# A change to a kernel

A Trainium2 kernel in raw Bass. Each change is traced through the code before it is run; then its result is given, and at the end why.

## The inputs

From the reference program:

~~~python
D_MODEL = 1024
BATCH = 1
SEQ = 1024
DEPTH = 1
HGRN_HEADS = 4
HGRN_DK = 128
HGRN_DV = 128
HGRN_WIDTH = HGRN_HEADS * HGRN_DK
CHUNK = 64
ATTN_HEADS = 8
ATTN_KV_HEADS = 2
ATTN_GROUP = ATTN_HEADS // ATTN_KV_HEADS
ATTN_HD = 64
ATTN_WIDTH = ATTN_HEADS * ATTN_HD
KV_WIDTH = ATTN_KV_HEADS * ATTN_HD
WINDOW = 128
BLOCK = 128
MIX_WIDTH = HGRN_HEADS * HGRN_DV + ATTN_WIDTH
PROJ_WIDTH = 4 * HGRN_WIDTH + ATTN_WIDTH + 2 * KV_WIDTH
SPLITS = [HGRN_WIDTH, 2 * HGRN_WIDTH, 3 * HGRN_WIDTH, 4 * HGRN_WIDTH,
          4 * HGRN_WIDTH + ATTN_WIDTH, 4 * HGRN_WIDTH + ATTN_WIDTH + KV_WIDTH]
D_FF = -(-8 * D_MODEL // (3 * 256)) * 256
EPS = 1e-6
NEG_INF = -1e30
kernel_name = "hymba_hgrn2_swa_sink_block"
_drawn_inputs = setup_inputs
def setup_inputs(seed: int = 0) -> dict:
    key = jax.random.key(seed)
    ks = jax.random.split(key, 14)
    f32 = jnp.float32
    nrm = lambda k, shape, scale: jax.random.normal(k, shape, f32) * scale
    return {
        "x": jax.random.normal(ks[0], (BATCH, SEQ, D_MODEL), f32),
        "norm1_gain": 1.0 + nrm(ks[1], (DEPTH, D_MODEL), 0.02),
        "w_in": nrm(ks[2], (DEPTH, D_MODEL, PROJ_WIDTH), D_MODEL ** -0.5),
        "hgrn_lb_logits": nrm(ks[3], (DEPTH + 1, HGRN_WIDTH), 0.5),
        "hgrn_out_gain": 1.0 + nrm(ks[4], (DEPTH, HGRN_DV), 0.02),
        "q_norm_gain": 1.0 + nrm(ks[5], (DEPTH, ATTN_HD), 0.02),
        "k_norm_gain": 1.0 + nrm(ks[6], (DEPTH, ATTN_HD), 0.02),
        "attn_sinks": nrm(ks[7], (DEPTH, ATTN_HEADS), 0.5),
        "w_out": nrm(ks[8], (DEPTH, MIX_WIDTH, D_MODEL), MIX_WIDTH ** -0.5),
        "norm2_gain": 1.0 + nrm(ks[9], (DEPTH, D_MODEL), 0.02),
        "w_ffn_gate": nrm(ks[10], (DEPTH, D_MODEL, D_FF), D_MODEL ** -0.5),
        "w_ffn_up": nrm(ks[11], (DEPTH, D_MODEL, D_FF), D_MODEL ** -0.5),
        "w_ffn_down": nrm(ks[12], (DEPTH, D_FF, D_MODEL), D_FF ** -0.5),
    }
def setup_inputs(seed=0):
    import zlib
    import numpy as np
    out = dict(_drawn_inputs(seed))
    spreads = {}
    factors = {'norm1_gain': 4.031,
     'hgrn_out_gain': 6.507,
     'q_norm_gain': 8.0,
     'k_norm_gain': 8.0,
     'attn_sinks': 64.0,
     'norm2_gain': 12.306}
    for name, (base, spread) in spreads.items():
        noise = np.random.default_rng([zlib.crc32(name.encode()), seed]).standard_normal(out[name].shape)
        drawn = base * np.exp(spread * noise) if base else spread * noise
        out[name] = __import__('jax').numpy.asarray(drawn.astype(out[name].dtype))
    for name, factor in factors.items():
        out[name] = (out[name] * factor).astype(out[name].dtype)
    return out
~~~

## The kernel

This version passes the check below. Parts that the changes do not touch are left out, as marked.

~~~python
from contextlib import ExitStack
import concourse.bass as bass
from concourse import mybir
ALU = mybir.AluOpType
ACT = mybir.ActivationFunctionType
AX = mybir.AxisListType
F32 = mybir.dt.float32
F32R = mybir.dt.float32r
BF16 = mybir.dt.bfloat16
I8 = mybir.dt.int8
P = 128
D = 1024
T = 1024
KT = D // P
HALF = 512
NH = 4
NC = T // P
HD = 64
AH, KVH = 8, 2
GRP = AH // KVH
VW = (NH * P + KVH * HD) // 2
F = 2816
FT = F // P
# ... lines 24 to 30 left out
V_FIRST = 5
# ... lines 32 to 37 left out
def schedule():
    def proj(tiles):
        return [("P", 2 * u + half, part) for u in tiles for half in range(2) for part in range(4)]
# ... lines 41 to 52 left out
    def mix(dense, steps, lead=0):
# ... lines 54 to 74 left out
    order = [("W", 0), ("WL", 0), ("W", 1), ("WL", 1)]
# ... lines 76 to 82 left out
    steps = []
    for i in range(units + LAG + 1):
        steps.append([s for s in (("PV", i - LAG - 1), ("TR", i - LAG), ("SN", i - 2), ("SC", i), ("SE", i - 1))
                      if 0 <= s[1] < units])
    order += mix(take(14), steps[:units]) + mix(take(4), steps[units:units + LAG])
    order += [("H1", 0)]
    steps = [steps[units + LAG], [("HK", 0)], [("HQ", 0)], [("HS", 0)], [("H2", 0)], [("LV", 0, 0)],
             [("HD", 0)], [("LX", 0, 0), ("KT", 0)], [("KE", 0), ("LV", 0, 1), ("LV", 0, 2)]]
    order += mix(take(8 + H0_EXTRA), steps)
    for h in range(NH):
        last = h == NH - 1
        steps = []
# ... lines 95 to 98 left out
        steps[0] = [("LX", h, 1), ("LV", h, 3)] + steps[0]
# ... lines 100 to 104 left out
        if last:
            steps[5] += [("MS", 6), ("ML", 6)]
            order += mix(take(n_p + 32 - taken[0]), steps)
            order += [("XW", 0)]
            steps = [[("OC", h, c)] for c in range(NC)]
            steps += [[("NS", 1)], [("NM", 1), ("NL", 1)], [("NX", 1)], [("NH", 1), ("NY", 1)]]
            steps[4] += [("NS", 0)]
# ... lines 112 to 119 stand in the diff
                for step in mix(take(n_p - taken[0]), steps[:6]):
                    order += [step]
                    if step[:2] == ("P", 2 * N_PROJ - 1):
                        order += [("MS", step[2])] + ([("ML", step[2] - 1)] if step[2] else [])
                order += [("ML", 3)] + mix(take(TAIL), steps[6:])
            else:
                order += mix(take(24 * (h + 2) - taken[0]), steps)
            order += [step for _, step in due if step[0] == "W"] + [("H1", h + 1)]
# ... lines 128 to 134 left out
            steps[6] += [("HD", h + 1)]
            steps[8] += [("LX", h + 1, 0), ("KT", h + 1)]
            steps += [[("KE", h + 1), ("LV", h + 1, 1), ("LV", h + 1, 2)]]
            if h == NH - 2:
                steps[5] += [("MS", 4)]
                steps[6] += [("ML", 4), ("MS", 5)]
                steps[7] += [("ML", 5)]
# ... lines 142 to 151 stand in the diff
    with ctx:
        used = {}
        def at(name, kb, shape, dt=F32):
            return nc.alloc_sbuf_tensor_at(name, shape, dt, offset=16640 + int(kb * KB))
# ... lines 156 to 164 left out
        S = at("S", 5.5, [P, 2, P])
# ... lines 166 to 172 left out
        sink, nsink = small[:, 52:60], small[:, 60:68]
# ... lines 174 to 177 left out
        nmax, rsum, esink, den, rden = (smax[:, 12 * i:12 * i + 12] for i in range(5))
# ... lines 179 to 199 left out
        kqhi = at("kqhi", 147, [P, 5, T], F32R)
        kqn = [at(f"kqn{i}", kb, [P, T]) for i, kb in enumerate((199, 107, 111, 115, 119))]
        kqlo = [at(f"kqlo{i}", kb, [P, T], F32R) for i, kb in enumerate((199, 107, 111, 115, 119))]
# ... lines 203 to 205 left out
        pT = at("pT", 179, [P, 2, GRP * P])
# ... lines 207 to 212 left out
        A = at("A", 175, [P, T])
# ... lines 214 to 231 left out
        g0raw, u0raw = at("g0raw", 39, [P, D]), at("u0raw", 43, [P, D])
        g0lo, u0lo = at("g0lo", 39, [P, D], F32R), at("u0lo", 43, [P, D], F32R)
        g0hi, u0hi = at("g0hi", 47, [P, D], F32R), at("u0hi", 51, [P, D], F32R)
        graw = [at(f"graw{i}", kb, [P, D]) for i, kb in enumerate((187, 179))]
# ... lines 236 to 238 left out
        uraw = [at(f"uraw{i}", kb, [P, D]) for i, kb in enumerate((191, 7))]
        ahi, alo = at("a22hi", 175, [P, HALF], F32R), at("a22lo", 177, [P, HALF], F32R)
        s12 = [at(f"s12raw{i}", kb, [P, D]) for i, kb in enumerate((171, 199))]
        s12lo = [at(f"s12lo{i}", kb, [P, D], F32R) for i, kb in enumerate((171, 199))]
        s12hi = [at(f"s12hi{i}", kb, [P, D], F32R) for i, kb in enumerate((151, 167))]
        s34 = at("s34raw", 155, [P, D])
        s34hi, s34lo = at("s34hi", 159, [P, D], F32R), at("s34lo", 163, [P, D], F32R)
        sg1, sg2, p5s, upg = (at(name, kb, [P, HALF])
# ... lines 247 to 271 stand in the diff
        ps = ctx.enter_context(nc.psum_tensor("ps", [P, 8, HALF], F32))
# ... lines 273 to 277 left out
        s_whi, s_wlo = sem("unit_hi"), sem("unit_lo")
# ... lines 279 to 290 left out
        s_scm, s_masked, s_amx, s_anm, s_asn = (sem("scores"), sem("scores_masked"), sem("row_max"),
# ... lines 292 to 294 left out
        s_pv, s_attev = sem("att_out"), sem("att_out_evac")
# ... lines 296 to 304 left out
        s_hst = [sem(f"h{x}_stored") for x in range(2)]
        s_nsq, s_nacc, s_nss, s_nln, s_nrs = (sem("n2_square"), sem("n2_added"), sem("n2_sum"), sem("n2_ln"),
                                              sem("n2_rstd"))
        s_un = sem("u2_tile")
        s_w0 = [sem("gate0_or_down_w0_in"), sem("up0_or_down_w1_in")]
        s_w0hi, s_w0lo = sem("group0_hi"), sem("group0_lo")
        s_b12hi, s_b12lo = sem("b12_hi"), sem("b12_lo")
        s_first = sem("group0_product")
        s_t1, s_t2, s_t3, s_t4 = sem("t1"), sem("t2"), sem("t3"), sem("t4")
        s_ohi, s_olo = sem("operand_hi"), sem("operand_lo")
        s_graw = [sem(f"gate_w{i}_in") for i in range(2)]
        s_uraw = [sem(f"up_w{i}_in") for i in range(2)]
        s_sum = sem("weight_sums")
        s_ghi, s_glo, s_12hi, s_12lo = sem("gate_w_hi"), sem("gate_w_lo"), sem("s12_hi"), sem("s12_lo")
        s_34hi, s_34lo, s_22hi, s_22lo = sem("s34_hi"), sem("s34_lo"), sem("a22_hi"), sem("a22_lo")
        s_prod = sem("product")
        s_seedb, s_seedc, s_p5s = sem("p1_in_b"), sem("p1p6_in_c"), sem("p5_kept")
        s_sg1, s_sg2, s_c12, s_c22 = sem("silu_t1"), sem("silu_t2"), sem("gate_t2"), sem("up_t2")
        s_hid1, s_hid2 = sem("hidden_t1"), sem("hidden_t2")
        s_tsum, s_hidout = sem("hidden_sums"), sem("hidden_stored")
# ... lines 325 to 328 left out
        s_asum, s_ahi, s_alo = sem("down_w_sums"), sem("down_w_hi"), sem("down_w_lo")
# ... lines 330 to 333 left out
        order = schedule()
        N_CONST = 6
        def nk(i):
            return P if i < 2 else 2 * P
# ... lines 338 to 345 left out
        GROUPS = FT
        LAST = GROUPS - 1
# ... lines 348 to 353 left out
        done = {pg: i + 1 for i, pg in enumerate(products)}
# ... lines 355 to 374 left out
        def _(sp):
# ... lines 376 to 424 left out
            def unit_in(j, i):
                a, b = PIECE[i]
                sp.dma_start(ubraw[j % 3][i][:, :, :], hidD[j, :, a:b, :]).then_inc(s_ub[j % 3][i], 16)
            def weights_in(s, a, b):
                for i, j in enumerate(stage_pairs(s)):
                    sp.dma_start(araw[s % 2][i][:, a:b, :], wd[j, :, s % 2, a:b, :])\
                        .then_inc((s_a3 if a == 0 else s_a1)[s % 2], 16)
            def residual_in(q):
                for t in range(4):
                    m = 4 * (q // 2) + q % 2 + 2 * (t // 2)
                    sp.dma_start(yacc[q][:, t, :], hD[t % 2, m, :, :]).then_inc(s_yin[q], 16)
            for g in range(1, GROUPS):
                if g + 2 < GROUPS:
                    b, n = up_buffer(g + 2)
# ... lines 439 to 472 stand in the diff
                n = 2 * s - 3
                unit = 3 <= s < STAGES - 1
                if unit:
                    if s == STAGES - 2:
                        sp.wait_ge(s_hidout, 16 * (GROUPS // 2))
                    sp.wait_ge(s_dprod, ddone[5, n])
                    unit_in(s, 0)
# ... lines 480 to 505 left out
        def _(pool):
# ... lines 507 to 564 left out
            for step in order:
# ... lines 566 to 571 left out
                elif step[0] == "SN":
                    i = step[1]
                    r, n_keys = i % 3, nk(i)
# ... lines 575 to 593 left out
                elif step[0] == "LV":
# ... lines 595 to 604 left out
                    nc.gpsimd.tensor_tensor(DD[lv % 2][:, :].rearrange("p (b l) -> p b l", l=2 * L), b4, mid,
                                            ALU.subtract).then_inc(s_lvs, 1)
                elif step[0] == "XS":
                    weight_sums(step[1])
            def hidden_2(g):
# ... lines 610 to 619 stand in the diff
                n = 4 * (g // 2)
                pool.wait_ge(s_hid1, g + 1)
# ... lines 622 to 627 stand in the diff
                    nc.gpsimd.tensor_tensor(t2_, b22, t1_, ALU.subtract).then_inc(s_tsum, 1)
                    pool.wait_ge(s_tsum, n + 3)
                    nc.gpsimd.tensor_tensor(t4_, b21, t2_, ALU.subtract).then_inc(s_tsum, 1)
            def down_sums(s):
                b, prs = s % 2, stage_pairs(s)
                loads = 16 * sum(len(stage_pairs(i)) for i in range(b, s + 1, 2))
                if s >= 2:
                    pool.wait_ge(s_dprod, ddone[7, 2 * s - 3])
                elif s == 1:
# ... lines 637 to 644 stand in the diff
                    nc.gpsimd.tensor_tensor(m[:, 0, :], r[:, 0, :], r[:, 1, :], ALU.subtract).then_inc(s_asum, 1)
                n = 2 * a_base(s) + len(prs)
                pool.wait_ge(s_asum, n)
                pool.wait_ge(s_a1[b], 8 * N_UNITS + loads)
                for i in range(len(prs)):
                    r = araw[b][i]
                    nc.gpsimd.tensor_tensor(r[:, 1, :], r[:, 1, :], r[:, 3, :], ALU.add).then_inc(s_asum, 1)
                n += len(prs)
                pool.wait_ge(s_asum, n)
                for i in range(len(prs)):
                    r, m = araw[b][i], asum[b][i]
                    nc.gpsimd.tensor_tensor(m[:, 1, :], r[:, 1, :], r[:, 0, :], ALU.subtract).then_inc(s_asum, 1)
                n += len(prs)
                pool.wait_ge(s_asum, n)
                for i in range(len(prs)):
                    r, m = araw[b][i], asum[b][i]
                    nc.gpsimd.tensor_tensor(m[:, 2, :], r[:, 2, :], m[:, 1, :], ALU.subtract).then_inc(s_asum, 1)
            def fold_p5(q):
                n = N - 8 + q
                pool.wait_ge(s_dadd, dadded["C22", n])
                nc.gpsimd.tensor_tensor(yacc[q][:, 1, :], yacc[q][:, 1, :], p5acc[q][:, :], ALU.add).then_inc(s_fold, 1)
                nc.gpsimd.tensor_tensor(yacc[q][:, 3, :], yacc[q][:, 3, :], p5acc[q][:, :], ALU.add).then_inc(s_fold, 1)
            for x in range(2):
                for i, m in enumerate((0, 2, 4)):
                    pool.wait_ge(s_nsq, 8 * x + m + 2)
                    nc.gpsimd.tensor_tensor(nsq[x][m][:, :], nsq[x][m][:, :], nsq[x][m + 1][:, :], ALU.add)\
# ... lines 671 to 673 left out
            hidden_sums(0)
# ... lines 675 to 686 stand in the diff
                    fold_p5(2 * (s - STAGES + 2))
                    fold_p5(2 * (s - STAGES + 2) + 1)
        @block.scalar
        def _(act):
# ... lines 691 to 745 left out
            for step in order:
# ... lines 747 to 895 left out
                elif kind == "NH":
# ... lines 897 to 900 left out
                    nc.scalar.activation(mhi3[:, t], rec[:, NH - 1, t], ACT.Copy).then_inc(s_mhi, 1)
                elif kind == "XH":
                    act.wait_ge(s_w0[0], 16)
                    nc.scalar.activation(g0hi[:, :], g0raw[:, :], ACT.Copy).then_inc(s_w0hi, 1)
                    act.wait_ge(s_w0[1], 16)
                    nc.scalar.activation(u0hi[:, :], u0raw[:, :], ACT.Copy).then_inc(s_w0hi, 1)
                elif kind == "O" and step[1] >= 32:
                    m, x2 = out_tile(step[1])
                    act.wait_ge(s_oadd, step[1] + 1)
# ... lines 910 to 919 stand in the diff
                    operand_hi(k // 4, k % 4, k % 4 + 1, h[:, 0, k, :])
            def b12_hi(k):
                act.wait_ge(s_un, KT + k + 1)
                nc.scalar.activation(b12hi[:, k, :], h[:, 1, k, :], ACT.Copy).then_inc(s_b12hi, 1)
            def seed_b(g):
                a, b, c, e = banks(g)
                act.wait_ge(s_prod, done[1, g])
                if g >= 2:
                    act.wait_ge(s_hid1, g - 1)
# ... lines 929 to 931 left out
            def seed_c(g):
                a, b, c, e = banks(g)
                act.wait_ge(s_prod, done[6, g])
                if g == 2:
                    act.wait_ge(s_sg2, 1)
                elif g > 2:
                    act.wait_ge(s_c12, g - 2)
                nc.scalar.activation(ps[:, c, :], ps[:, b, :], ACT.Copy).then_inc(s_seedc, 1)
# ... lines 940 to 959 left out
            def unit_hi(j, i):
                act.wait_ge(s_ub[j % 3][i], 32 + 16 * (j // 3 + 1))
                if j == 0 and i == 0:
                    act.wait_ge(s_prod, done[5, LAST])
# ... lines 964 to 970 stand in the diff
                act.wait_ge(s_asum, 2 * a_base(s) + 2 * n)
                if s == 1:
# ... lines 973 to 983 stand in the diff
                if n >= 2:
                    act.wait_ge(s_dadd, dadded["C21", n - 2])
                else:
                    act.wait_ge(s_hid1, LAST + n)
                nc.scalar.activation(ps[:, b, :], ps[:, a, :], ACT.Copy).then_inc(s_dseedb, 1)
# ... lines 989 to 1019 left out
            for c in range(2):
                act.wait_ge(s_t3, c + 1)
# ... lines 1022 to 1029 stand in the diff
            a22_hi(1)
            silu_1(1)
            s12_hi(2)
            silu_2(1)
            for g in range(2, GROUPS):
# ... lines 1035 to 1055 stand in the diff
                silu_2(g)
            down_seed_b(0)
            weight_hi(1, 1)
            unit_hi(1, 0)
            down_seed_c(0)
            sums_hi(1, 1)
            unit_hi(1, 1)
# ... lines 1063 to 1084 left out
        def _(pe):
            def three(out, whi_, wlo_, xhi_, xlo_, first, last, seeded=False):
                nc.tensor.matmul(out, whi_, xhi_, start=first, stop=False, skip_group_check=seeded)
                nc.tensor.matmul(out, whi_, xlo_, start=False, stop=False, skip_group_check=seeded)
                return nc.tensor.matmul(out, wlo_, xhi_, start=False, stop=last, skip_group_check=seeded)
            def value_part(g, k):
                n, t = g // NC, g % NC
# ... lines 1092 to 1102 stand in the diff
                if half == 0:
                    pe.wait_ge(s_olo, k + 1)
                    hi, lo = ohi[k // 4][:, k % 4, :], olo[k // 4][:, k % 4, :]
                elif k < 4:
                    pe.wait_ge(s_b12lo, k + 1)
                    hi, lo = b12hi[:, k, :], b12lo[:, k, :]
                else:
                    pe.wait_ge(s_olo, 8 + k - 3)
                    hi, lo = ohi[2][:, k - 4, :], olo[2][:, k - 4, :]
# ... lines 1112 to 1117 left out
            for k in range(KT):
                pe.wait_ge(s_vlo, k + 1)
                pe.wait_ge(s_ulo, k + 1)
                for g in range(V_FIRST):
                    mm = value_part(g, k)
# ... lines 1123 to 1128 left out
            for k in range(KT):
                mm = value_part(V_FIRST, k)
# ... lines 1131 to 1133 left out
            for t in range(NC):
                mm = nc.tensor.transpose(ps[:, 6 + t // 4, (t % 4) * P:(t % 4 + 1) * P],
                                         rs[:, t * P:(t + 1) * P], ident[:, :])
            mm.then_inc(s_rt, 1)
            for step in order:
# ... lines 1139 to 1151 left out
                elif kind == "P":
# ... lines 1153 to 1157 left out
                    for k in (part, part + 4) if u == N_PROJ - 1 else (2 * part, 2 * part + 1):
                        w = slice(k * P, (k + 1) * P)
                        t = slice(half * HALF, (half + 1) * HALF)
                        mm = three(ps[:, g % 3, :], whi[u % 2][:, w], wlo[u % 2][:, w], uhi[:, k, t],
# ... lines 1162 to 1166 left out
                elif kind == "O":
                    _, g, part = step
# ... lines 1169 to 1181 left out
                    for k in range(2 * part, min(2 * part + 2, n_k)):
# ... lines 1183 to 1187 left out
                        w, t = slice(w0, w0 + P), slice(half * HALF, (half + 1) * HALF)
                        mhi, mlo = ((mhi0[:, k, t], mlo0[:, k, t]) if grp == 0 else
                                    (mhi1[:, k, t], mlo1[:, k, t]) if grp == 1 else (mhi3[:, t], mlo3[:, t]))
                        mm = three(ps[:, out_bank(g), :], whi[u % 2][:, w], wlo[u % 2][:, w], mhi, mlo,
                                   k == 0, k == n_k - 1)
# ... lines 1193 to 1199 stand in the diff
                    first_group(0, step[2])
                elif kind == "AM":
# ... lines 1202 to 1208 left out
                    for half in range(2):
                        t = slice(half * HALF, (half + 1) * HALF)
                        nc.tensor.matmul(ps[:, 3 + half, :], blkr[:, :], asqhi[:, t], start=True, stop=False)
                        nc.tensor.matmul(ps[:, 3 + half, :], blkr[:, :], asqlo[:, t], start=False, stop=True)\
# ... lines 1213 to 1228 stand in the diff
                    pe.wait_ge(s_prob, i + 1)
                    for b in range(nk(i) // P):
                        cur = b == nk(i) // P - 1
# ... lines 1232 to 1235 left out
                        for j in range(GRP):
                            mm = nc.tensor.transpose(ps[:, 6 if cur else 5, j * P:(j + 1) * P],
                                                     sc[:, i % 3, j, b * P:(b + 1) * P], ident[:, :])
# ... lines 1239 to 1255 stand in the diff
                    if hh:
                        pe.wait_ge(s_cp, 14 * hh)
                        pe.wait_ge(s_st, NC * hh)
                    for c in range(NC):
                        mm = nc.tensor.transpose(ps[:, 3 + c // 4, (c % 4) * P:(c % 4 + 1) * P],
                                                 DD[1][:, c * P:(c + 1) * P], ident[:, :])
                        if c % 4 == 3:
                            mm.then_inc(s_kt, 1)
                elif kind == "LM":
# ... lines 1265 to 1269 left out
                    for c in range(NC):
                        done = 2 * (7 * hh + lv - 1) + c // 4 + 1
# ... lines 1272 to 1274 left out
                        mm = nc.tensor.matmul(ps[:, 3 + c // 4, (c % 4) * P:(c % 4 + 1) * P], lhs[:, cs], rhs[:, cs],
# ... lines 1276 to 1278 left out
                elif kind == "OC":
# ... lines 1280 to 1291 left out
                    mm = nc.tensor.matmul(out, vh, A[:, cs], start=True, stop=(c == 0))
# ... lines 1293 to 1360 left out
            def down_product(p, n):
# ... lines 1362 to 1364 left out
                bank = {1: a, 2: a, 3: c, 4: b, 5: e, 6: b, 7: b}[p]
                wslot = {1: 0, 5: 1, 2: 2, 4: 3, 7: 4, 6: 5, 3: 6}[p]
                xslot = {1: 0, 5: 1, 6: 2, 2: 3, 3: 4, 7: 5, 4: 6}[p]
                piece = xslot // 2
# ... lines 1369 to 1374 left out
                elif p == 5:
                    if n >= 2:
                        pe.wait_ge(s_dadd, dadded["E", n - 2] if n < N - 2 else dadded["E22", n - 2])
                    else:
                        pe.wait_ge(s_p5s, LAST - 1 + n)
# ... lines 1380 to 1387 left out
                    pe.wait_ge(s_dadd, dadded["C22", n])
# ... lines 1389 to 1397 stand in the diff
            for k in range(KT):
# ... lines 1399 to 1418 left out
        def _(dve):
# ... lines 1420 to 1445 left out
            def norm_tile(x, k):
                dve.wait_ge(s_nrs, x + 1)
                dve.wait_ge(s_hst[x], 16 * KT)
                nc.vector.scalar_tensor_tensor(h[:, x, k, :], h[:, x, k, :], g2[:, k:k + 1], nrs[:, x, :], ALU.mult,
                                               ALU.mult).then_inc(s_un, 1)
# ... lines 1451 to 1468 left out
            for step in order:
# ... lines 1470 to 1521 left out
                elif kind == "AD":
# ... lines 1523 to 1525 left out
                    nc.vector.tensor_tensor(asqlo[:, :], asq[:, i % 2, :], asqhi[:, :].bitcast(F32), ALU.subtract)\
                        .then_inc(s_asl, 1)
                elif kind == "AL":
                    i = step[1]
                    dve.wait_ge(s_kqhi, i + 1)
                    nc.vector.tensor_tensor(kqlo[i][:, :], kqn[i][:, :], kqhi[:, i, :].bitcast(F32),
# ... lines 1532 to 1538 stand in the diff
                    if i >= 3:
                        dve.wait_ge(s_tr, tr_count(i - 3))
                    sv = sc[:, r, :, 0:n_keys]
                    pv = ps[:, 3:5, :].rearrange("p b (j n) -> p (b j) n", j=2)[:, :, 0:n_keys]
                    mv = wmask[:, 2 * P - n_keys:2 * P].unsqueeze(1).broadcast_to([P, GRP, n_keys])
                    nc.vector.tensor_tensor(sv, pv, mv, ALU.add).then_inc(s_masked, 1)
                    dve.wait_ge(s_masked, i + 1)
# ... lines 1546 to 1555 stand in the diff
                    dve.wait_ge(s_exp, 5 * (i + 1))
                    nc.vector.tensor_tensor(den[:, q4], rsum[:, q4], esink[:, q4], ALU.add).then_inc(s_den, 1)
# ... lines 1558 to 1560 left out
                elif kind == "TR":
                    i = step[1]
                    dve.wait_ge(s_tr, tr_count(i))
                    if i:
                        dve.wait_ge(s_pv, i)
# ... lines 1566 to 1638 left out
                elif kind == "OX":
                    _, hh, part = step
# ... lines 1641 to 1649 left out
                elif kind == "ML":
                    i = step[1]
                    dve.wait_ge(s_mhi, i + 1)
                    if i < 4:
                        dst, src, hi = mlo0[:, i, :], att[:, i, :], mhi0[:, i, :]
                    else:
                        dst, src, hi = mlo1[:, i - 4, :], rec[:, i - 4, :], mhi1[:, i - 4, :]
                    nc.vector.tensor_tensor(dst, src, hi.bitcast(F32), ALU.subtract).then_inc(s_mlo, 1)
                elif kind == "NX":
                    x2 = step[1]
                    t = slice(x2 * HALF, (x2 + 1) * HALF)
                    dve.wait_ge(s_ors, NH - 1 + x2 + 1)
                    nc.vector.scalar_tensor_tensor(rec[:, NH - 1, t], rec[:, NH - 1, t], og, M[0][:, t], ALU.mult,
                                                   ALU.mult).then_inc(s_on1, 1)
                    dve.wait_ge(s_on1, NH - 1 + x2 + 1)
                    dve.wait_ge(s_gm, NH)
                    nc.vector.tensor_tensor(rec[:, NH - 1, t], rec[:, NH - 1, t], rawg[(NH - 1) % 2][:, t], ALU.mult)\
                        .then_inc(s_on, 1)
                elif kind == "NY":
                    x2 = step[1]
                    t = slice(x2 * HALF, (x2 + 1) * HALF)
# ... lines 1671 to 1688 stand in the diff
                    .then_inc(s_b12lo, 1)
            def hid_1(g):
                if g:
                    dve.wait_ge(s_prod, done[4, g])
# ... lines 1693 to 1695 left out
                if g >= 2:
                    dve.wait_ge(s_hidout, 16 * (g // 2))
# ... lines 1698 to 1702 left out
            def hid_2_first():
                dve.wait_ge(s_first, 4)
                dve.wait_ge(s_sg2, 1)
                dve.wait_ge(s_t3, 2)
                nc.vector.tensor_tensor(hst[:, 7, :], ps[:, banks(0)[3], :], sg2[:, :], ALU.mult).then_inc(s_hid2, 1)
            def gate_2(g):
# ... lines 1709 to 1711 left out
                nc.vector.tensor_tensor(sg2[:, :], ps[:, banks(g)[2], :], p5s[:, :], ALU.add).then_inc(s_c12, 1)
            def up_2(g):
                dve.wait_ge(s_prod, done[7, g])
                dve.wait_ge(s_hid2, g)
                nc.vector.tensor_tensor(upg[:, :], ps[:, banks(g)[1], :], p5s[:, :], ALU.add).then_inc(s_c22, 1)
            def unit_lo(j, i):
                dve.wait_ge(s_ubhi, 4 * j + i + 1)
                nc.vector.tensor_tensor(ublo[j % 3][i][:, :, :], ubraw[j % 3][i][:, :, :],
                                        ubhi[j % 3][i][:, :, :].bitcast(F32), ALU.subtract).then_inc(s_ublo, 1)
            def weight_lo(s, i):
# ... lines 1722 to 1733 stand in the diff
                t = {"C11": 0, "C12": 1, "C21": 2, "C22": 3, "E12": 1, "E22": 3}[what]
                bank = banks(n)[{"C11": 0, "C12": 2, "C21": 1, "C22": 1, "E12": 3, "E22": 3}[what]]
# ... lines 1736 to 1773 left out
            for c in range(2):
                kk = slice(2 * c, 2 * c + 2)
                dve.wait_ge(s_un, 12 + 2 * c + 2)
                if c == 0:
                    dve.wait_ge(s_first, 4)
                nc.vector.tensor_tensor(t3[:, kk, :], h[:, 1, 4 + 2 * c:6 + 2 * c, :], h[:, 1, kk, :], ALU.subtract)\
                    .then_inc(s_t3, 1)
                dve.wait_ge(s_t3, c + 1)
                dve.wait_ge(s_b12lo, 4)
                nc.vector.tensor_tensor(t2[:, kk, :], t3[:, kk, :], h[:, 0, kk, :], ALU.add).then_inc(s_t2, 1)
            for c in range(2):
                operand_lo(5, 2 * c, 2 * c + 2, t2[:, 2 * c:2 * c + 2, :], 15 + c)
# ... lines 1786 to 1792 stand in the diff
                dve.wait_ge(s_t2, c + 1)
                dve.wait_ge(s_olo, 8)
                nc.vector.tensor_tensor(h[:, 0, 4 + 2 * c:6 + 2 * c, :], h[:, 0, 4 + 2 * c:6 + 2 * c, :], t2[:, kk, :],
                                        ALU.subtract).then_inc(s_t4, 1)
            for c in range(2):
                operand_lo(3, 2 * c, 2 * c + 2, h[:, 0, 4 + 2 * c:6 + 2 * c, :], 19 + c)
# ... lines 1799 to 1804 stand in the diff
                s34_lo(g)
                hid_1(g - 1)
                a22_lo(g)
                if g < LAST:
# ... lines 1809 to 1820 stand in the diff
            weight_lo(1, 1)
# ... lines 1822 to 1888 left out
    hq, hf, hi, hg = (w[:, i * hw:(i + 1) * hw] for i in range(4))
# ... lines 1890 to 1913 left out
        "wg": tiles(np.asarray(w_ffn_gate)[0]),
# ... lines 1915 to 1933 left out
~~~

## The check

Each version is built for the chip and then run in the instruction-level simulator with its race detector on. The run must end, and the outputs must be finite and agree with the reference within bounds. A version can fail by a data race, a semaphore race, a deadlock, NaN or inf, wrong values, a read of memory that it has not written, or a refusal by the build. The simulator fills memory that was never written with NaN and refuses most reads of bytes that still belong to an earlier tile.

## Change 1, to the kernel above

~~~diff
--- before.py
+++ after.py
@@ -112,8 +112,10 @@
             steps[5] += [("NM", 0), ("NL", 0)]
             steps[6] += [("NX", 0)]
             steps[7] += [("NH", 0), ("NY", 0)]
-            steps[8] += [("XH", 0), ("XG", 1), ("XU", 1)]
-            steps[9] += [("XL", 0)]
+            steps[2] += [("XH", 0)]
+            steps[4] += [("XL", 0)]
+            steps[6] += [("XL", 1)]
+            steps[8] += [("XG", 1), ("XU", 1)]
             order += mix(take(len(dense) - taken[0]) + [("O", 32 + g, 0) for g in range(8)], steps)
         else:
             if h == NH - 2:
@@ -142,10 +144,15 @@
                 order += mix(take(OUT_EARLY - TAIL), steps)
             else:
                 order += mix(take(8 + OC_EXTRA), steps, lead=1)
-    order += [("XS", 1), ("SS", 0)]
-    order += [("O", 40 + g, 0) for g in range(3)]
+    def outs(*g):
+        return [("O", 40 + i, 0) for i in g]
+    order += outs(0, 1) + [("XS", 1), ("SS", 0, 0), ("SS", 0, 1)] + outs(2) + [("NT", 0)] + outs(3) + [("NT", 1), ("OL", 0)]
     for k in range(KT):
-        order += [("FG", 0, k)] + ([("O", 43 + k, 0)] if k < 5 else [("SS", 1)] if k == 6 else [])
+        order += [("FG", 0, k)]
+        order += [("SS", 1, k - 4)] if k in (4, 5) else []
+        order += [("NT", k + 2)] if k + 2 < KT else []
+        order += [("OL", k + 1)] if k + 1 < KT else []
+        order += outs(4 + k) if k < 4 else []
     return order
 def build(nc, xT, wv, wproj, wo_a, wo_b, wo_c, wg, wu, wd, gain1, gain2, lbl, ogain, qgain, kgain, sinks, yT):
     ctx = ExitStack()
@@ -247,25 +254,27 @@
                               for name, kb in (("sg1", 87), ("sg2", 89), ("p5s", 123), ("up2", 125)))
         hst = at("hst", 23, [P, 8, HALF])
         araw = [[at(f"araw{b}{i}", kb, [P, 4, 2 * P]) for i, kb in enumerate(kbs)]
-                for b, kbs in enumerate(((187, 199), (171, 195)))]
+                for b, kbs in enumerate(((203, 199), (171, 195)))]
         arlo = [[at(f"arlo{b}{i}", kb, [P, 4, 2 * P], F32R) for i, kb in enumerate(kbs)]
-                for b, kbs in enumerate(((187, 199), (171, 195)))]
+                for b, kbs in enumerate(((203, 199), (171, 195)))]
         asum = [[at(f"asum{b}{i}", kb, [P, 3, 2 * P]) for i, kb in enumerate(kbs)]
-                for b, kbs in enumerate(((203, 175), (191, 151)))]
+                for b, kbs in enumerate(((11, 175), (191, 151)))]
         aslo = [[at(f"aslo{b}{i}", kb, [P, 3, 2 * P], F32R) for i, kb in enumerate(kbs)]
-                for b, kbs in enumerate(((203, 175), (191, 151)))]
-        adhi = [[at(f"adhi{b}{i}", kb, [P, 7, 2 * P], F32R) for i, kb in enumerate(kbs)]
-                for b, kbs in enumerate(((7, 29), (179, 39)))]
+                for b, kbs in enumerate(((11, 175), (191, 151)))]
+        arhi = [[at(f"arhi{b}{i}", kb, [P, 4, 2 * P], F32R) for i, kb in enumerate(kbs)]
+                for b, kbs in enumerate(((7, 23), (179, 39)))]
+        ashi = [[at(f"ashi{b}{i}", kb, [P, 3, 2 * P], F32R) for i, kb in enumerate(kbs)]
+                for b, kbs in enumerate(((187, 27), (183, 43)))]
         PIECE = ((0, 2), (2, 4), (4, 6), (6, 7))
-        lo_kb = ((91, 95, 99, 103), (107, 111, 115, 119), (143, 147, 127, 131))
-        hi_kb = ((71, 75, 79, 83), (55, 59, 63, 67), (15, 19, 23, 27))
+        lo_kb = ((91, 95, 99, 103), (107, 111, 115, 119), (135, 139, 155, 159))
+        hi_kb = ((71, 75, 79, 83), (55, 59, 63, 67), (15, 19, 87, 123))
         ubraw = [[at(f"ubraw{r}{i}", kb, [P, PIECE[i][1] - PIECE[i][0], HALF]) for i, kb in enumerate(kbs)]
                  for r, kbs in enumerate(lo_kb)]
         ublo = [[at(f"ublo{r}{i}", kb, [P, PIECE[i][1] - PIECE[i][0], HALF], F32R) for i, kb in enumerate(kbs)]
                 for r, kbs in enumerate(lo_kb)]
         ubhi = [[at(f"ubhi{r}{i}", kb, [P, PIECE[i][1] - PIECE[i][0], HALF], F32R) for i, kb in enumerate(kbs)]
                 for r, kbs in enumerate(hi_kb)]
-        yacc = [at(f"yacc{q}", kb, [P, 4, HALF]) for q, kb in enumerate((135, 155, 163, 47))]
+        yacc = [at(f"yacc{q}", kb, [P, 4, HALF]) for q, kb in enumerate((143, 127, 163, 47))]
         p5acc = [at(f"p5acc{q}", kb, [P, HALF]) for q, kb in enumerate((105, 85, 121, 69))]
         hD = nc.dram_tensor("h_kept", (2, KT, P, HALF), F32, kind="Internal").ap()
         hidD = nc.dram_tensor("hidden", (FT // 2, P, 7, HALF), F32, kind="Internal").ap()
@@ -439,34 +448,38 @@
                     sp.wait_ge(s_sum, 4 * g)
                     sp.wait_ge(s_22lo, g)
                     sp.dma_start(uraw[b][:, :], wu[g + 2, :, :]).then_inc(s_uraw[b], 16)
-                    sp.wait_ge(s_prod, done[2, g])
-                    sp.dma_start(graw[g % 2][:, :], wg[g + 2, :, :]).then_inc(s_graw[g % 2], 16)
-                if g == LAST - 1:
-                    sp.wait_ge(s_prod, done[2, g])
-                    for s in range(2):
-                        weights_in(s, 0, 3)
-                        weights_in(s, 3, 4)
                 if g % 2 == 0:
                     j = g // 2 - 1
                     sp.wait_ge(s_tsum, 4 * j + 4)
                     sp.dma_start(hidD[j, :, :, :], hst[:, 0:7, :]).then_inc(s_hidout, 16)
+                if g + 2 < GROUPS:
+                    sp.wait_ge(s_prod, done[2, g])
+                    sp.dma_start(graw[g % 2][:, :], wg[g + 2, :, :]).then_inc(s_graw[g % 2], 16)
+                if g == LAST - 2:
+                    weights_in(0, 0, 3)
+                    weights_in(0, 3, 4)
+                if g == LAST - 1:
+                    sp.wait_ge(s_prod, done[2, g])
+                    weights_in(1, 0, 3)
+                    weights_in(1, 3, 4)
             sp.wait_ge(s_hidout, 16 * 3)
             sp.wait_ge(s_prod, done[1, LAST])
             for i in range(4):
                 unit_in(0, i)
+            sp.wait_ge(s_hst[0], 16 * KT)
+            sp.wait_ge(s_hst[1], 16 * KT)
+            sp.wait_ge(s_prod, done[6, LAST])
+            residual_in(0)
+            residual_in(1)
             sp.wait_ge(s_prod, done[2, LAST])
             for i in range(4):
                 unit_in(1, i)
-            sp.wait_ge(s_hst[0], 16 * KT)
-            sp.wait_ge(s_hst[1], 16 * KT)
             sp.wait_ge(s_prod, done[7, LAST])
-            residual_in(0)
-            residual_in(1)
-            for i in range(4):
-                unit_in(2, i)
             residual_in(2)
             sp.wait_ge(s_prod, done[4, LAST])
             residual_in(3)
+            for i in range(4):
+                unit_in(2, i)
             sp.wait_ge(s_tsum, 4 * (GROUPS // 2))
             sp.dma_start(hidD[GROUPS // 2 - 1, :, :, :], hst[:, 0:7, :]).then_inc(s_hidout, 16)
             for s in range(2, STAGES):
@@ -610,10 +623,12 @@
                 if g:
                     pool.wait_ge(s_sg2, g + 1)
                     pool.wait_ge(s_c22, g)
-                    if g >= 2:
+                    if g == 1:
+                        pool.wait_ge(s_t3, 2)
+                    elif g % 2:
                         pool.wait_ge(s_hidout, 16 * (g // 2))
                     else:
-                        pool.wait_ge(s_t3, 2)
+                        pool.wait_ge(s_tsum, 2 * g)
                     nc.gpsimd.tensor_tensor(hst[:, 4 if g % 2 else 7, :], sg2[:, :], upg[:, :], ALU.mult)\
                         .then_inc(s_hid2, 1)
             def hidden_sums(g):
@@ -622,6 +637,8 @@
                 pool.wait_ge(s_hid2, g + 1)
                 b11, t1_, t2_, b21, b22, t3_, t4_, b12 = (hst[:, i, :] for i in range(8))
                 if g % 2 == 0:
+                    if g:
+                        pool.wait_ge(s_hidout, 8 * g)
                     nc.gpsimd.tensor_tensor(t1_, b12, b11, ALU.subtract).then_inc(s_tsum, 1)
                 else:
                     nc.gpsimd.tensor_tensor(t3_, b22, b12, ALU.subtract).then_inc(s_tsum, 1)
@@ -637,8 +654,7 @@
                     pool.wait_ge(s_22lo, LAST)
                     pool.wait_ge(s_prod, done[6, LAST - 1])
                 else:
-                    pool.wait_ge(s_nrs, 2)
-                    pool.wait_ge(s_un, 2 * KT)
+                    pool.wait_ge(s_prod, done[1, 3])
                 pool.wait_ge(s_a3[b], 16 + loads)
                 for i in range(len(prs)):
                     r, m = araw[b][i], asum[b][i]
@@ -675,12 +691,12 @@
             for g in range(1, GROUPS):
                 if 2 <= g < LAST:
                     weight_sums(g + 1)
+                if g == LAST - 1:
+                    down_sums(0)
                 if g == LAST:
                     down_sums(1)
                 hidden_2(g)
                 hidden_sums(g)
-                if g == LAST - 1:
-                    down_sums(0)
             for s in range(2, STAGES):
                 down_sums(s)
                 if s >= STAGES - 2:
@@ -910,10 +926,10 @@
                     if step[1] == 32:
                         act.wait_ge(s_oc, NC * NH)
                     nc.scalar.activation(nsq[x2][m][:, :], h[:, x2, m, :], ACT.Square).then_inc(s_nsq, 1)
-                elif kind == "SS" and step[1] == 0:
+                elif kind == "SS" and step[1:] == (0, 1):
                     norm_rstd(0)
-                elif kind == "FG":
-                    k = step[2]
+                elif kind == "OL":
+                    k = step[1]
                     act.wait_ge(s_un, k + 1)
                     if k == 0:
                         act.wait_ge(s_omm, 32)
@@ -964,7 +980,8 @@
                 if j == 1 and i == 0:
                     act.wait_ge(s_prod, done[3, LAST])
                 if j == 2 and i == 2:
-                    act.wait_ge(s_hidout, 16 * (GROUPS // 2))
+                    act.wait_ge(s_hid1, GROUPS)
+                    act.wait_ge(s_hid2, GROUPS)
                 nc.scalar.activation(ubhi[j % 3][i][:, :, :], ubraw[j % 3][i][:, :, :], ACT.Copy).then_inc(s_ubhi, 1)
             def weight_hi(s, i):
                 b, n = s % 2, len(stage_pairs(s))
@@ -973,11 +990,15 @@
                     act.wait_ge(s_prod, done[(2, 7)[i], LAST])
                 if s == 2 and i == 1:
                     act.wait_ge(s_hidout, 16 * (GROUPS // 2))
-                nc.scalar.activation(adhi[b][i][:, 0:4, :], araw[b][i][:, :, :], ACT.Copy).then_inc(s_ahi, 1)
+                if s == 0:
+                    act.wait_ge(s_sum, 4 * (GROUPS - 2))
+                    act.wait_ge(s_22lo, GROUPS - 2)
+                    act.wait_ge(s_prod, done[2, LAST - 1])
+                nc.scalar.activation(arhi[b][i][:, :, :], araw[b][i][:, :, :], ACT.Copy).then_inc(s_ahi, 1)
             def sums_hi(s, i):
                 b, n = s % 2, len(stage_pairs(s))
                 act.wait_ge(s_asum, 2 * a_base(s) + 4 * n)
-                nc.scalar.activation(adhi[b][i][:, 4:7, :], asum[b][i][:, :, :], ACT.Copy).then_inc(s_ahi, 1)
+                nc.scalar.activation(ashi[b][i][:, :, :], asum[b][i][:, :, :], ACT.Copy).then_inc(s_ahi, 1)
             def down_seed_b(n):
                 a, b, c, e = banks(n)
                 act.wait_ge(s_dprod, ddone[1, n])
@@ -1022,8 +1043,8 @@
                 if c == 0:
                     act.wait_ge(s_first, 4)
                 operand_hi(6, 2 * c, 2 * c + 2, t3[:, 2 * c:2 * c + 2, :])
+            seed_c(1)
             gate_hi(2)
-            seed_c(1)
             for c in range(2):
                 act.wait_ge(s_t4, c + 1)
                 operand_hi(3, 2 * c, 2 * c + 2, h[:, 0, 4 + 2 * c:6 + 2 * c, :])
@@ -1035,21 +1056,19 @@
                 s34_hi(g)
                 seed_b(g)
                 a22_hi(g)
-                if g == LAST:
-                    weight_hi(0, 0)
-                    sums_hi(0, 0)
                 keep_p5(g)
                 if g < LAST:
                     gate_hi(g + 1)
-                else:
-                    unit_hi(0, 0)
                 seed_c(g)
                 if g < LAST:
                     s12_hi(g + 1)
                 else:
-                    for i in range(1, 4):
+                    for i in range(4):
                         unit_hi(0, i)
                 silu_1(g)
+                if g == LAST - 1:
+                    weight_hi(0, 0)
+                    sums_hi(0, 0)
                 if g == LAST:
                     weight_hi(1, 0)
                     sums_hi(1, 0)
@@ -1092,11 +1111,12 @@
                 tok, w = slice(t * P, (t + 1) * P), slice(k * VW, (k + 1) * VW)
                 return three(ps[:, g % 8, 0:VW], uhi[:, k, tok], ulo[:, k, tok], vhi[n][:, w], vlo[n][:, w],
                              k == 0, k == KT - 1)
-            def norm_sum(x):
-                for i, m in enumerate((0, 2, 4, 6, 7)):
+            def norm_sum(x, part):
+                for i, m in ((0, 0), (1, 2), (2, 4)) if part == 0 else ((3, 6), (4, 7)):
                     pe.wait_ge(*((s_nacc, 3 * x + i + 1) if i < 3 else (s_nsq, 8 * x + m + 1)))
                     mm = nc.tensor.matmul(ps[:, 4 + x, :], ones[:, :], nsq[x][m][:, :], start=m == 0, stop=m == 7)
-                mm.then_inc(s_nss, 1)
+                if part:
+                    mm.then_inc(s_nss, 1)
             def first_group(half, k):
                 a, b, c, e = banks(0)
                 w = slice(k * P, (k + 1) * P)
@@ -1193,7 +1213,7 @@
                     if k == n_k - 1:
                         mm.then_inc(s_omm, 1)
                 elif kind == "SS":
-                    norm_sum(step[1])
+                    norm_sum(step[1], step[2])
                 elif kind == "FG":
                     if step[2] == 0:
                         pe.wait_ge(s_w0lo, 2)
@@ -1213,16 +1233,22 @@
                             .then_inc(s_ass, 1)
                 elif kind == "SC":
                     i = step[1]
-                    n, g = i // 2, i % 2
+                    n, pair = i // 2, i % 2
                     if i == 0:
                         pe.wait_ge(s_kqlo, 5)
                     else:
                         pe.wait_ge(s_masked, i)
-                    rows = slice(HD * g, HD * g + HD)
                     qs, ks = slice(n * P, (n + 1) * P), slice(max(n - 1, 0) * P, max(n + 1, 2) * P)
-                    for j in range(GRP):
-                        mm = three(ps[:, 3 + j // 2, (j % 2) * 2 * P:(j % 2 + 1) * 2 * P], kqhi[rows, 1 + j, qs],
-                                   kqlo[1 + j][rows, qs], kqhi[rows, 0, ks], kqlo[0][rows, ks], True, True)
+                    for j in range(2):
+                        hq = 1 + 2 * pair + j
+                        outs = [ps[:, 3 + g, j * 2 * P:(j + 1) * 2 * P] for g in range(KVH)]
+                        rows = [slice(HD * g, HD * g + HD) for g in range(KVH)]
+                        for out, r in zip(outs, rows):
+                            nc.tensor.matmul(out, kqhi[r, hq, qs], kqhi[r, 0, ks], start=True, stop=False)
+                        for out, r in zip(outs, rows):
+                            nc.tensor.matmul(out, kqhi[r, hq, qs], kqlo[0][r, ks], start=False, stop=False)
+                        for out, r in zip(outs, rows):
+                            mm = nc.tensor.matmul(out, kqlo[hq][r, qs], kqhi[r, 0, ks], start=False, stop=True)
                     mm.then_inc(s_scm, 1)
                 elif kind == "TR":
                     i = step[1]
@@ -1239,17 +1265,19 @@
                         mm.then_inc(s_tr, 1)
                 elif kind == "PV":
                     i = step[1]
-                    n, g = i // 2, i % 2
-                    if g == 0 and n:
+                    n, pair = i // 2, i % 2
+                    if pair == 0 and n:
                         pe.wait_ge(s_attev, n)
                     if n:
                         pe.wait_ge(s_pte0, i - 1)
                     pe.wait_ge(s_pte1, i + 1)
-                    out = ps[HD * g:HD * g + HD, 7, :]
-                    vc = slice(NH * P + HD * g, NH * P + HD * g + HD)
-                    if n:
-                        nc.tensor.matmul(out, v[:, n - 1, vc], pT[:, 0, :], start=True, stop=False)
-                    nc.tensor.matmul(out, v[:, n, vc], pT[:, 1, :], start=(n == 0), stop=True).then_inc(s_pv, 1)
+                    for t in range(0 if n else 1, 2):
+                        for g in range(KVH):
+                            mm = nc.tensor.matmul(ps[HD * g:HD * g + HD, 7, pair * 2 * P:(pair + 1) * 2 * P],
+                                                  v[:, n - 1 + t, NH * P + HD * g:NH * P + HD * g + HD],
+                                                  pT[:, t, g * 2 * P:(g + 1) * 2 * P],
+                                                  start=(t == 0 or n == 0), stop=(t == 1))
+                    mm.then_inc(s_pv, 1)
                 elif kind == "KT":
                     hh = step[1]
                     pe.wait_ge(s_kd, hh + 1)
@@ -1389,9 +1417,10 @@
                 pe.wait_ge(s_ublo, 4 * max(prs) + piece + 1)
                 w = slice(q * P, (q + 1) * P)
                 for i, j in enumerate(prs):
-                    w_lo = arlo[s % 2][i][:, wslot, w] if wslot < 4 else aslo[s % 2][i][:, wslot - 4, w]
+                    w_hi, w_lo = ((arhi[s % 2][i][:, wslot, w], arlo[s % 2][i][:, wslot, w]) if wslot < 4 else
+                                  (ashi[s % 2][i][:, wslot - 4, w], aslo[s % 2][i][:, wslot - 4, w]))
                     x = xslot - 2 * piece
-                    mm = three(ps[:, bank, :], adhi[s % 2][i][:, wslot, w], w_lo, ubhi[j % 3][piece][:, x, :],
+                    mm = three(ps[:, bank, :], w_hi, w_lo, ubhi[j % 3][piece][:, x, :],
                                ublo[j % 3][piece][:, x, :], p in (1, 5) and i == 0, i == len(prs) - 1,
                                seeded=p not in (1, 5))
                 mm.then_inc(s_dprod, 1)
@@ -1532,7 +1561,7 @@
                                             ALU.subtract).then_inc(s_kqlo, 1)
                 elif kind == "SC":
                     i = step[1]
-                    r, g, n_keys = i % 3, i % 2, nk(i)
+                    r, pair, n_keys = i % 3, i % 2, nk(i)
                     dve.wait_ge(s_scm, i + 1)
                     if i == 0:
                         dve.wait_ge(s_setup, 1)
@@ -1546,10 +1575,11 @@
                     nm = nmax[:, 4 * r:4 * r + 4]
                     nc.vector.tensor_reduce(nm, sv, AX.X, ALU.max, negate=True).then_inc(s_amx, 1)
                     dve.wait_ge(s_amx, i + 1)
-                    nc.vector.tensor_tensor(nm, nm, nsink[:, GRP * g:GRP * g + GRP], ALU.min).then_inc(s_anm, 1)
+                    nmv, esv = (a.rearrange("p (g j) -> p g j", g=KVH) for a in (nm, esink[:, 4 * r:4 * r + 4]))
+                    nsv, skv = (a.rearrange("p (g u j) -> p g u j", g=KVH, u=2)[:, :, pair, :] for a in (nsink, sink))
+                    nc.vector.tensor_tensor(nmv, nmv, nsv, ALU.min).then_inc(s_anm, 1)
                     dve.wait_ge(s_anm, i + 1)
-                    nc.vector.tensor_tensor(esink[:, 4 * r:4 * r + 4], nm, sink[:, GRP * g:GRP * g + GRP], ALU.add)\
-                        .then_inc(s_asn, 1)
+                    nc.vector.tensor_tensor(esv, nmv, skv, ALU.add).then_inc(s_asn, 1)
                 elif kind == "SN":
                     i = step[1]
                     q4 = slice(4 * (i % 3), 4 * (i % 3) + 4)
@@ -1671,18 +1701,16 @@
                     dve.wait_ge(s_mhi, 7 + x2 + 1)
                     nc.vector.tensor_tensor(mlo3[:, t], rec[:, NH - 1, t], mhi3[:, t].bitcast(F32), ALU.subtract)\
                         .then_inc(s_mlo, 1)
-                elif kind == "FG":
-                    k = step[2]
-                    if k == 0:
-                        norm_tile(0, 0)
-                    if k + 1 < KT:
-                        norm_tile(0, k + 1)
+                elif kind == "NT":
+                    norm_tile(0, step[1])
+                elif kind == "OL":
+                    k = step[1]
                     operand_lo(k // 4, k % 4, k % 4 + 1, h[:, 0, k, :], k + 1)
                 elif kind == "XL":
-                    for i, (lo, raw, hi) in enumerate(((g0lo, g0raw, g0hi), (u0lo, u0raw, u0hi))):
-                        dve.wait_ge(s_w0hi, i + 1)
-                        nc.vector.tensor_tensor(lo[:, :], raw[:, :], hi[:, :].bitcast(F32), ALU.subtract)\
-                            .then_inc(s_w0lo, 1)
+                    i = step[1]
+                    lo, raw, hi = ((g0lo, g0raw, g0hi), (u0lo, u0raw, u0hi))[i]
+                    dve.wait_ge(s_w0hi, i + 1)
+                    nc.vector.tensor_tensor(lo[:, :], raw[:, :], hi[:, :].bitcast(F32), ALU.subtract).then_inc(s_w0lo, 1)
             def b12_lo(k):
                 dve.wait_ge(s_b12hi, k + 1)
                 nc.vector.tensor_tensor(b12lo[:, k, :], h[:, 1, k, :], b12hi[:, k, :].bitcast(F32), ALU.subtract)\
@@ -1722,12 +1750,12 @@
                 b, n = s % 2, len(stage_pairs(s))
                 dve.wait_ge(s_ahi, a_base(s) + i + 1 + (s == 1 and i == 1))
                 dve.wait_ge(s_asum, 2 * a_base(s) + 4 * n)
-                nc.vector.tensor_tensor(arlo[b][i][:, :, :], araw[b][i][:, :, :], adhi[b][i][:, 0:4, :].bitcast(F32),
+                nc.vector.tensor_tensor(arlo[b][i][:, :, :], araw[b][i][:, :, :], arhi[b][i][:, :, :].bitcast(F32),
                                         ALU.subtract).then_inc(s_alo, 1)
             def sums_lo(s, i):
                 b, n = s % 2, len(stage_pairs(s))
                 dve.wait_ge(s_ahi, a_base(s) + n + i + 1 - (s == 1 and i == 0))
-                nc.vector.tensor_tensor(aslo[b][i][:, :, :], asum[b][i][:, :, :], adhi[b][i][:, 4:7, :].bitcast(F32),
+                nc.vector.tensor_tensor(aslo[b][i][:, :, :], asum[b][i][:, :, :], ashi[b][i][:, :, :].bitcast(F32),
                                         ALU.subtract).then_inc(s_alo, 1)
             def down_add(what, n):
                 q = n % 4
@@ -1786,7 +1814,6 @@
             s34_lo(1)
             for c in range(2):
                 operand_lo(6, 2 * c, 2 * c + 2, t3[:, 2 * c:2 * c + 2, :], 17 + c)
-            hid_2_first()
             gate_lo(2)
             for c in range(2):
                 kk = slice(2 * c, 2 * c + 2)
@@ -1799,6 +1826,7 @@
             a22_lo(1)
             gate_2(1)
             up_2(1)
+            hid_2_first()
             hid_1(0)
             s12_lo(2)
             for g in range(2, GROUPS):
@@ -1809,12 +1837,13 @@
                     gate_lo(g + 1)
                     s12_lo(g + 1)
                 else:
-                    weight_lo(0, 0)
-                    sums_lo(0, 0)
                     for i in range(4):
                         unit_lo(0, i)
                 gate_2(g)
                 up_2(g)
+                if g == LAST - 1:
+                    weight_lo(0, 0)
+                    sums_lo(0, 0)
             weight_lo(1, 0)
             sums_lo(1, 0)
             hid_1(LAST)
~~~

### Trace

1. The hunks, in order.
   - `schedule()`, last head: XH moves to `steps[2]`, XL splits over `steps[4]` and `steps[6]`, and XG/XU stay at `steps[8]`.
   - `schedule()`, tail: SS gains a part, NT and OL replace the FG work on ACT and DVE, and the O steps 40..47 are respread.
   - Buffers: `araw`/`arlo` and `asum`/`aslo` of slot 00 move, `adhi` splits into `arhi` and `ashi`, ring 2 of `ubraw`/`ubhi` moves, and so do `yacc` 0 and 1.
   - SP: the hidden store comes before the gate load, stage 0 weights come at g = 19, and the residual loads come earlier.
   - Pool: waits change in `hidden_2`, `hidden_sums` and `down_sums`, and `down_sums(0)` runs ahead of `hidden_2` at g = 20.
   - ACT: OL replaces FG, the waits of `unit_hi` and `weight_hi` change, `seed_c(1)` precedes `gate_hi(2)`, and stage 0 work moves to g = 20.
   - PE: `norm_sum` has parts, SC and PV run over head pairs, and `down_product` picks `arhi` or `ashi`.
   - DVE: sink views, NT, OL, XL, `weight_lo`/`sums_lo` on the new names, `hid_2_first()` after `up_2(1)`, and stage 0 lo work at g = 20.

2. The tail order. It gives outs 40, 41, XS, SS(0,0), SS(0,1), 42, NT 0, 43, NT 1, OL 0. Then k = 0 gives FG 0, NT 2, OL 1, out 44; k = 3 gives FG 3, NT 5, OL 4, out 47; k = 5 gives FG 5, SS(1,1), NT 7, OL 6; k = 6 gives FG 6, OL 7; k = 7 gives FG 7. Tiles 0..7 each appear once in NT and once in OL, and each OL precedes its FG. ACT's `s_un >= k+1` has NT k ahead of OL k on DVE. The SS(0) pair covers m = 0, 2, 4, 6, 7, and only part 1 increments `s_nss`, so its count stays one per half.

3. XH writes `g0hi`, `u0hi` at 47..55 six steps earlier. Do the earlier tenants still get read? XH waits only on `s_w0[0]` and `s_w0[1]`; the tenants and the conditions of those loads are in left-out lines. It cannot be decided here.

4. Attention by pairs. Step i = 2n + pair takes tile `hq = 1 + 2*pair + j`. Group g sits in rows 64g..64g+63 and writes bank 3+g, columns 256j. Two row tiles therefore write two different banks, the case that the Trainium skill's PSUM page does not list as a collision. Within a bank, j = 0 finishes its three matmuls before j = 1's start clears the bits, so nothing accumulates onto cleared bits. The DVE read `"p b (j n) -> p (b j) n"` then orders rows as (g, j). The sink view `"p (g u j)"` at `pair` gives head 4g + 2*pair + j, which is right, and `nmv` and `esv` are [P, 2, 2] in the same order.

5. PV reads `pT[:, t, g*256:(g+1)*256]`, matching (g, j), and writes bank 7, partitions 64g.., columns 256*pair. The groups open together for g = 0 and g = 1 lie in different quadrants, which the PSUM page calls independent. Pair 1's start clears bits only, after pair 0's sums are complete. For n = 0 only t = 1 runs, with `start` true and `v[:, 0]`. The columns come out as 2*pair + j, as before. Sound.

6. The hidden ring. `hst` slot 7 is rewritten at even g after `s_tsum >= 2*g`. For g = 2 that is 4, after `hidden_sums(1)` read b12. Slot 1 at even g waits `s_hidout >= 8*g`: 16 at g = 2, and the store of j = 0 is issued in SP's trip 2 after `s_tsum >= 4`. At g = 20 it is 160, ten stores. The store goes ahead of the gate load, but `hidden_sums(g-1)` needs only weights loaded in earlier trips, so SP is not caught in a cycle there.

7. Buffers of the down phase. `araw00` is 203..207, ending at byte 16640 + 207*1024 = 228608, under 229376. `arhi01` 23..27 and `ashi01` 27..30 lie in `hst`. In the printed text, slot 01 is first named at s = 2, i = 1, where `weight_hi` waits `s_hidout` for all eleven stores. `ubhi22` at 87 covers `sg1` and `sg2` and now waits `s_hid1` and `s_hid2` at 22. `ubhi23` at 123 covers `p5s`, whose last reader `up_2(21)` feeds the 22nd `s_hid2`. Who holds 11..15, 127..135 and 143..151 before is left out.

8. `weight_hi(0, 0)` at g = 20 writes 7..11, which is `uraw1`, and waits `s_sum >= 80`, `s_22lo >= 20`, `done[2, 20]`. Which group last used `uraw1` depends on `up_buffer`, unseen. Its `s_asum` wait is fed by `down_sums(0)`, ahead of `hidden_2(20)` in Pool's trip 20, whose loads SP issues in trip 19. No cycle appears there.

9. DVE's move of `hid_2_first()`. The new sequence is `a22_lo(1)`, `gate_2(1)`, `up_2(1)`, `hid_2_first()`, `hid_1(0)`. The body of `up_2` is printed whole: `dve.wait_ge(s_prod, done[7, g])`, then `dve.wait_ge(s_hid2, g)`, then the add that increments `s_c22`. With g = 1 DVE must see `s_hid2 >= 1` before it goes on. Who gives that first increment?

10. The printed sources of `s_hid2` are two. `hid_2_first` ends in `.then_inc(s_hid2, 1)`; on the same in-order DVE stream it now stands behind the wait. The other is Pool's `hidden_2(g)`, guarded by `if g:`. For g = 1 it waits `pool.wait_ge(s_c22, g)`, that is `s_c22 >= 1`, which only `up_2(1)` raises. Moreover Pool runs `hidden_sums(0)` first, and that waits `pool.wait_ge(s_hid2, g + 1)`, the same missing increment.

11. Could DVE step around it? A wait stops the instructions after it on the queue, and the Trainium skill's PSUM page calls VectorE's queue strict FIFO. So `s_hid2` stays at 0: `up_2(1)` waits for `hid_2_first`, which is behind it, or for `hidden_2(1)`, which waits for `up_2(1)`. Before the change `hid_2_first()` stood before `gate_lo(2)`, so the count was already 1. The loop is closed on every schedule, and it depends on no data.

12. Remaining places. `down_product` reads `arhi` for wslot 0..3 and `ashi` for 4..6 (index wslot - 4, three rows): legal and written under those names. `seed_c(1)` before `gate_hi(2)` needs only `done[6, 1]`, whose operands precede it in the printed order.

13. Weighing. The open points, early XH and the moved residual loads, rest on unseen tenants and might be races. The wait in `up_2(1)` for an increment issued later on the same engine is certain. The forecast is that DVE, then Pool, then the rest stop in the second FFN group and the run never ends.

Verdict before the run: it deadlocks (chance of passing: 3 in 100).

### Result

The version deadlocked.

~~~text
DeadlockException: Deadlock detected!
simulate(): machine quiescent with 9 timeline(s) still parked — deadlock:
  Core 0: PL waits for DVE, DVE waits for PL.
  Core 0: PL is stuck at I-943 (EventSemaphore, just before kernel.py:642): hidden_t1 (Sem239) is 0 and must be >= 1. DVE I-10610 (TensorTensor, kernel.py:1729) would add 1, but comes 7 instructions after I-10598, where DVE is stuck; 21 more instructions would add to it.
  Core 0: DVE is stuck at I-10598 (TensorTensor, kernel.py:1740): hidden_t2 (Sem240) is 0 and must be >= 1. PL I-948 (TensorTensor, kernel.py:632) would add 1, but comes 3 instructions after I-943, where PL is stuck; 21 more instructions would add to it.
  Core 0: PE is stuck at I-6130 (EventSemaphore, just before kernel.py:1106): up_t2 (Sem238) is 0 and must be >= 1. DVE I-10601 (TensorTensor, kernel.py:1744) would add 1, but comes 2 instructions after I-10598, where DVE is stuck; 20 more instructions would add to it.
  Core 0: SP is stuck at I-406 (DMACopy, kernel.py:450): a22_lo (Sem230) is 1 and must be >= 2. DVE I-10620 (TensorTensor, kernel.py:1468) would add 1, but comes 13 instructions after I-10598, where DVE is stuck; 19 more instructions would add to it.
  Core 0: ACT is stuck at I-2263 (Activation, kernel.py:968): hidden_t1 (Sem239) is 0 and must be >= 1. DVE I-10610 (TensorTensor, kernel.py:1729)
~~~

## Trying a fix

Steps 9 to 11 found the late `hid_2_first()`, one call low: DVE's I-10598 (line 1740) is likely `gate_2(1)`, since PE's `up_t2` (line 1744) is `up_2`. `hidden_t2` is 0, and `gate_2(1)` also overwrites `sg2`. So `hid_2_first()` must precede both. The ACT line is cut.

~~~diff
--- before.py
+++ after.py
@@ -1825,7 +1825,7 @@
                 operand_lo(3, 2 * c, 2 * c + 2, h[:, 0, 4 + 2 * c:6 + 2 * c, :], 19 + c)
             a22_lo(1)
+            hid_2_first()
             gate_2(1)
             up_2(1)
-            hid_2_first()
             hid_1(0)
             s12_lo(2)
~~~

DVE had passed `a22_lo(1)` without the increment, so nothing before `gate_2(1)` needs it. The first `s_hid2` count now precedes both waits, and `sg2` is read before its overwrite, while the call still comes later than originally. The waits of `hid_2_first` need nothing behind it on DVE. The remaining risk is a race on moved buffers, which the deadlock could have hidden. Chance of passing: 82 in 100.

The patched version passed the check.

The run confirms that the call's new place ends the deadlock and that no hidden fault then showed in the simulator; the patched version was not run on a chip. The patch cures the fault. It gives up only the delay of `hid_2_first()` past `gate_2(1)` and `up_2(1)`, and keeps its move behind `a22_lo(1)`. The wait of `gate_2(1)` on `s_hid2` stands in left-out lines, but the message shows it: line 1740 is four lines above the add of `up_2` at 1744, and that is the add of `gate_2`. Early `XH` and the moved buffers were never tested alone.

## Why change 1 failed

The deciding rule is that a wait holds everything behind it on VectorE, whose queue the Trainium skill's PSUM page calls strict FIFO. An increment issued behind such a wait cannot satisfy it. In the earlier passing kernel the call stood before `gate_lo(2)`, ahead of DVE's own waits on its count in the second group. A chip would hang too: the cycle is in the code's semaphores.

The trace in hindsight. The forecast was right, by the real cause. Steps 9 to 11 decided it. Step 11 misplaces the stop: "`up_2(1)` waits for `hid_2_first`, which is behind it". That wait would fail too, but DVE is parked one call earlier, at `gate_2(1)`, on the same `s_hid2` >= 1; that wait was left out. Step 10 is incomplete: Pool's first stop is `s_hid1` >= 1 in `hidden_sums(0)`, ahead of the `s_hid2` wait it quotes. The other recounted numbers hold, such as 228608 bytes and ten stores at g = 20. Steps 3, 7 and 8 left early XH, the moved buffers and `uraw1` open on left-out lines; the patched version keeps all of them and passes the simulator, which settles nothing for the chip.

To carry over. When a call that increments a semaphore moves later on an in-order engine, check each wait that it now stands behind. None of them may need that increment, either directly or through another engine that is itself waiting for it, unless another increment can come in time.
